# A change to a kernel

A Trainium2 kernel in raw Bass. Each change is traced through the code before it is run; then its result is given, and at the end why.

## The inputs

From the reference program:

~~~python
D_MODEL = 2048
BATCH = 1
SEQ = 256
DEPTH = 2
GRID_W = 64
CTX_LEN = 256
D_MLSTM = D_MODEL // 2
N_MLSTM_HEADS = 4
MLSTM_HEAD_DIM = D_MLSTM // N_MLSTM_HEADS
MLSTM_CHUNK = 64
QK_CONV = 3
N_DIR = 2
D_POOL = D_MODEL - D_MLSTM
POOL_WINDOWS = (2, 4, 8, 16)
N_POOL_GROUPS = len(POOL_WINDOWS)
POOL_GROUP_DIM = D_POOL // N_POOL_GROUPS
N_GATE = 2 * N_DIR * N_MLSTM_HEADS
N_IN_EVEN = 5 * D_MLSTM + N_GATE + 2 * D_POOL
EVEN_SPLITS = (D_MLSTM, 2 * D_MLSTM, 3 * D_MLSTM, 4 * D_MLSTM, 5 * D_MLSTM,
               5 * D_MLSTM + N_GATE, 5 * D_MLSTM + N_GATE + D_POOL)
D_SGU = D_MODEL
N_SGU_HEADS = 8
SGU_HEAD_DIM = D_SGU // N_SGU_HEADS
SGU_CHUNK = 128
N_IN_ODD = 3 * D_SGU
N_EVEN = (DEPTH + 1) // 2
N_ODD = DEPTH // 2
DEEPNORM_ALPHA = (2.0 * DEPTH) ** 0.25
DEEPNORM_BETA = (8.0 * DEPTH) ** -0.25
LN_EPS = 1e-5
DEPTH_2 = 1
PLE_DIM = 256
RMS_EPS = 1e-6
N_HEADS = 16
QK_NOPE_DIM = 128
QK_ROPE_DIM = 64
V_HEAD_DIM = 128
QK_HEAD_DIM = QK_NOPE_DIM + QK_ROPE_DIM
def setup_inputs(seed=0):
    out = dict(first_inputs(seed))
    for name, value in second_inputs(seed + 1).items():
        if name != "x":
            out[name + "_2"] = value
    return out
def setup_inputs(seed=0):
    import zlib
    import numpy as np
    out = dict(_drawn_inputs(seed))
    spreads = {}
    factors = {'ctx': 2.855,
     'conv_qk': 2.719,
     'b_igate': 64.0,
     'mh_norm_g': 5.963,
     'pool_scale': 4.221,
     'sgu_ln_g': 4.774,
     'sgu_ln_b': 7.933,
     'b_sp': 3.501,
     'b_gate_2': 8.0,
     'q_norm_2': 4.816,
     'kv_norm_2': 3.941,
     'b_rg_a_2': 64.0,
     'b_rg_x_2': 64.0,
     'ple_norm_2': 26.025,
     'conv_b_2': 5.63,
     'ffn_norm_2': 2.923}
    for name, (base, spread) in spreads.items():
        noise = np.random.default_rng([zlib.crc32(name.encode()), seed]).standard_normal(out[name].shape)
        drawn = base * np.exp(spread * noise) if base else spread * noise
        out[name] = __import__('jax').numpy.asarray(drawn.astype(out[name].dtype))
    for name, factor in factors.items():
        out[name] = (out[name] * factor).astype(out[name].dtype)
    return out
~~~

## The kernel

This version passes the check below. Parts that the changes do not touch are left out, as marked.

~~~python
from contextlib import ExitStack
import numpy as np
import concourse.bass as bass
from concourse import mybir
F32 = mybir.dt.float32
F32R = mybir.dt.float32r
U32 = mybir.dt.uint32
F16 = mybir.dt.float16
ALU = mybir.AluOpType
ACT = mybir.ActivationFunctionType
AX = mybir.AxisListType.X
P = 128
T = 256
D = 2048
KC = D // P
# ... lines 16 to 19 left out
TILES = 4
# ... lines 21 to 37 left out
VEC = [("ada_b", 96), ("pln_g", 32), ("pln_b", 32), ("conv_q", 24), ("conv_k", 24), ("mh_g", 8), ("pool_s", 8),
# ... lines 39 to 55 left out
STAGES = [
    ("first", "N" * 36, 1, 0, "D"),
# ... lines 58 to 66 left out
    ("out0", "NNP" * 6 + "NPNPNN", 1, 1, "D"),
    ("v1", "NNPNNPNNPNNP" * 2, 1, 1, "D"),
# ... lines 69 to 92 left out
K0 = {"o": 4, "zm": 8, "up": 12, "out0": 8, "z1": 8}
# ... lines 94 to 100 left out
def plan():
    u = n = p = td = ta = t = 0
    out = {}
    for name, pattern, iters, tiles, eng in STAGES:
        s = Stage()
        s.name, s.pattern, s.iters, s.tiles, s.eng = name, pattern, iters, tiles, eng
        s.u0, s.n0, s.p0, s.t0, s.td, s.ta = u, n, p, t, td, ta
# ... lines 108 to 122 left out
PLAN, N_UNITS, N_SPLIT = plan()
# ... lines 124 to 130 left out
TURNS = {"v1": BY_GROUP, "cc": BY_GROUP, "wo": LAST_GROUP, "pq": LAST_GROUP}
LO_DVE = {"v1": (1,), "cc": (1,)}
# ... lines 133 to 138 left out
def program(nc, A, out):
    with ExitStack() as ctx:
# ... lines 141 to 154 left out
        mod = fixed("mod", [P, 96, 2], F32)
# ... lines 156 to 168 left out
        bank = [ctx.enter_context(nc.psum_tensor(f"bank{i}", [P, 512], F32)) for i in range(8)]
        sems = {}
        def S(name):
            if name not in sems:
                sems[name] = ctx.enter_context(nc.semaphore(name))
            return sems[name]
        slot_loaded = [S(f"slot_loaded{i}") for i in range(RING)]
        hi_done, lo_done, half_done = S("hi_done"), S("lo_done"), S("half_done")
        plain_done = S("plain_done")
        tile_free = {"D": S("tile_free_dve"), "A": S("tile_free_act")}
        def V(name, i=0, n=1):
            return vec[:, VOFF[name] + i:VOFF[name] + i + n]
        def C(name, a=0, b=None):
            w = dict(CON)[name]
            return con[:, COFF[name] + a:COFF[name] + (w if b is None else b)]
# ... lines 184 to 190 left out
        xl = [zone("xl_hi", 0, [P, KC, T], F32R), zone("xl_lo", 16, [P, KC, T], F32R)]
# ... lines 192 to 225 left out
        accs = {"out0": acc3, "v1": acc4, "z1": acc5}
# ... lines 227 to 292 left out
        SPLITS = {
            "out0": (xl, y0, "y0_hi", 0, "y0_ready", 2),
            "v1": (xl, tx, "xm1_hi", 0, "xm1", 0), "out1": (yh, uu, "y1_hi", 0, "y1_ready", 2),
            "cc": (xl, rt, "n2_hi", 0, "n2", 0), "ro": (ry, yr, "ry_hi", 0, "ry_ready", 0),
# ... lines 297 to 300 left out
        def _(sp):
# ... lines 302 to 310 left out
            for s in ORDER:
                L = len(s.pattern)
                def load(u, pos, it, first):
                    uu_ = s.u0 + pos
                    if first:
# ... lines 316 to 335 left out
        def iterations(eng, s, body, mid=None, peel=0):
            if s.iters > 1:
                cuts = sorted({0, peel, s.iters - 1} | (set() if mid is None else {mid[0]}))
                for a, b in zip(cuts, cuts[1:]):
                    if mid is not None and a == mid[0]:
                        mid[1]()
                    if b - a == 1:
                        body(a, False)
                        continue
                    with eng.Fori(a, b) as it:
                        body(it, False)
            body(s.iters - 1, True)
        @block.gpsimd
        def _(pool):
# ... lines 350 to 358 left out
            for s in ORDER[1:]:
                if s.npi:
# ... lines 361 to 365 left out
                    def body(it, last):
# ... lines 367 to 381 left out
                    body(0, False)
                    if iters > 1:
                        with pool.Fori(1, iters) as it:
                            body(it, False)
# ... lines 386 to 388 left out
        def _(pe):
# ... lines 390 to 396 left out
            def two_units(s, mv):
                for j, g in TURNS[s.name]:
                    n, f = s.n0 + j, g // 2
                    b = (2 * n + f) % NBUF
                    if g % 2 == 0:
                        pe.wait_ge(lo_done, 2 * n + f + 1)
                    if j == 0:
                        moving_ready(s.name, g)
                    if g == 0:
                        pe.wait_ge(tile_free[s.eng], s.base + j + 1)
                    for k in range(GR * g, GR * (g + 1)):
                        for w, x in ((hb, 0), (hb, 1), (lb, 0)):
                            mm = pe.matmul(bank[(s.t0 + j) % TILES][:, 0:T], w[b][:, (k % 8) * P:(k % 8 + 1) * P],
                                           mv[x][:, k, :], start=(k == 0 and w is hb and x == 0),
                                           stop=(k == KC - 1 and w is lb))
                    if j == 0 and g % 2 == 1:
                        mm.then_inc(half_done, 1)
                    if j == 1 and g == NG - 1:
                        mm.then_inc(half_done, 2)
            def n_unit(s, movs, per_tile, it, j):
                n_tiles = s.tiles // len(movs)
                n = s.n0 + j + it * s.npi
                for f in range(2):
                    b = (2 * (s.n0 + j) + f) % NBUF
                    pe.wait_ge(lo_done, 2 * n + f + 1)
                    for i in range(8 * f, min(8 * f + 8, n_tiles * per_tile)):
                        t, k = i // per_tile, i % per_tile
                        if s.name == "pg" and j == 0 and k == 3 * GR:
                            ple_sums(0, 3)
                        if s.name in SPLITS and isinstance(it, int) and it == 0 and j == 0 and k % GR == 0:
                            moving_ready(s.name, k // GR)
                        tile = [(j * n_tiles + t) * len(movs) + m for m in range(len(movs))]
                        if k == 0:
                            pe.wait_ge(tile_free[s.eng], s.base + tile[-1] + 1 + it * (s.npi * s.tiles))
                        for w, x in ((hb, 0), (hb, 1), (lb, 0)):
                            for m, mv in enumerate(movs):
                                mm = pe.matmul(bank[(s.t0 + tile[m]) % TILES][:, 0:T],
                                               w[b][:, (i % 8) * P:(i % 8 + 1) * P], mv[x][:, k, :],
# ... lines 435 to 446 stand in the diff
                s = PLAN["o"]
                pe.wait_ge(tile_free["D"], TILES + s.td)
                for j in range(s.npi):
                    n = s.n0 + j
                    for f in range(2):
                        u = (2 * n + f) % NBUF
                        pe.wait_ge(lo_done, 2 * n + f + 1)
                        for q in range(2):
                            k = 4 * (j % 4) + 2 * f + q
                            for w_, x in ((hb, 0), (hb, 1), (lb, 0)):
                                for t in range(2):
                                    mm = pe.matmul(bank[(s.t0 + 2 * (j // 4) + t) % TILES][:],
                                                   xl[x][:, k, t * P:(t + 1) * P], w_[u][:, q * 512:(q + 1) * 512],
                                                   start=(k == 0 and w_ is hb and x == 0),
                                                   stop=(k == KC - 1 and w_ is lb))
                        mm.then_inc(half_done, 1)
            def run(name, movs=None, per_tile=KC, extra=None, mid=None, early=False):
                s = PLAN[name]
                if s.td and name not in ("wo", "pq"):
                    pe.wait_ge(tile_free["D"], TILES + s.td)
                if s.ta and not early:
                    pe.wait_ge(tile_free["A"], TILES + s.ta)
                def body(it, last):
                    j = 0
                    for pos, kind in enumerate(s.pattern):
                        if kind == "P":
                            continue
                        if name not in TURNS or j > 1:
                            n_unit(s, movs, per_tile, it, j)
                        elif j == 0:
                            two_units(s, movs[0])
                        if extra is not None:
                            extra(it, j)
                        j += 1
                iterations(pe, s, body, mid, 1 if name in SPLITS else 0)
# ... lines 482 to 502 left out
            def keep(n, b):
                for _ in range(n):
                    pe.matmul(bank[b][:, 0:T], ident, con[:, 0:T], start=True, stop=True, skip_group_check=True)
# ... lines 506 to 533 left out
            def both_sets(dst, w, b, i, mvs, k, first, last):
                for w_, x in ((w[0], 0), (w[0], 1), (w[1], 0)):
                    for m, mv in enumerate(mvs):
                        mm = pe.matmul(dst[:, m * T:(m + 1) * T], w_[b][:, (i % 8) * P:(i % 8 + 1) * P], mv[x][:, k, :],
                                       start=(first and w_ is w[0] and x == 0 and m == 0), stop=(last and w_ is w[1]),
# ... lines 539 to 542 left out
            for n, (kind, g, i) in enumerate(FIRST):
# ... lines 544 to 550 left out
                for f in range(2):
                    b = (2 * n + f) % NBUF
                    pe.wait_ge(lo_done, 2 * n + f + 1)
                    for i in range(8 * f, 8 * f + 8):
                        mm = both_sets(bank[i % 4], (hb, lb), b, i, (xl, xc), GR * g + i // 4,
# ... lines 556 to 558 left out
            for f in range(2):
                b = (2 * n + f) % NBUF
                pe.wait_ge(lo_done, 2 * n + f + 1)
                for i in range(8 * f, 8 * f + 8):
                    mm = both_sets(bank[7], (hb, lb), b, i, (xl, xc), i, i == 0, i == KC - 1)
# ... lines 564 to 577 left out
            run("v", [xl, xc], extra=lambda it, j: v_transposes(j + 1))
            ada_sum(0)
# ... lines 580 to 586 left out
            run("k", [xl, xc], extra=lambda it, j: v_transposes(j + 5) if j < 3 else None)
            ada_sum(1)
# ... lines 589 to 595 left out
            run("q", [xl])
            o_tokens()
            run("zm", [xl], early=True)
            run("up", [xl])
            ada_sum(2)
            run("zp", [xl])
# ... lines 602 to 631 left out
                pe.wait_ge(S("probs_ready"), i + 1)
                if i >= 2:
                    pe.wait_ge(S("h_half") if d == 0 else S("h_tok"), hd)
                for c in range(2):
                    tiles = ([0, 1, 2], [0, 1, 2, 3])[c] if d == 0 else ([0, 1, 3, 2], [0, 1, 3])[c]
                    for n, t in enumerate(tiles):
                        mm = pe.matmul(bank[2 * (i % 2) + c][:, 0:257], pt[i % 2][:, t, c * P:(c + 1) * P], vv[:, t, hd, :],
                                       start=(n == 0), stop=(n == len(tiles) - 1), skip_group_check=True)
                mm.then_inc(S("num_done"), 1)
            def turn_head(g):
                pe.wait_ge(S("head_norm"), g + 1)
                if g:
                    pe.wait_ge(S("head_y"), g)
                for c in range(2):
                    for t in range(2):
                        mm = pe.transpose(bank[4][:, c * T + t * P:c * T + (t + 1) * P], hk[:, g, t, c * P:(c + 1) * P],
                                          ident)
                mm.then_inc(S("h_turned"), 1)
            pe.wait_ge(S("qk_silu"), 2)
            pe.wait_ge(S("v_tok"), 8 + 1)
            pe.wait_ge(S("scan_in"), 2)
            pe.wait_ge(S("bc_kept"), NH)
            scores(0)
            pe.wait_ge(S("y0"), 2)
            prob_value(0)
            scores(1)
            prob_value(1)
            prob_value(2)
            scores(2)
            prob_value(3)
            prob_value(4)
            prob_value(5)
            scores(3)
            prob_value(6)
            turn_head(0)
# ... lines 667 to 677 stand in the diff
            feature_sum(sq1, bank[6][:, 0:T], "lnv_in", 1, "lnv_sum")
            run("u1", [xl])
            pe.wait_ge(S("v1_norm"), NG)
            for g in range(8):
                if g >= 2:
                    pe.wait_ge(S("v1_tok"), g - 1)
                for i in range(4):
                    j = 4 * g + i
                    mm = pe.transpose(bank[5 + g % 2][:, i * P:(i + 1) * P], vf[:, j % 16, (j // 16) * P:(j // 16 + 1) * P],
                                      ident)
                mm.then_inc(S("v1_tp"), 1)
            w = slot_wait("wsp")
            pe.wait_ge(S("v1_tok"), 8)
            for c in range(KC):
                b = bank[4 + c % 4]
                if c >= 4:
                    pe.wait_ge(S("sgu_read"), c - 3)
                for t in range(2):
                    mm = pe.matmul(b[:, t * P:(t + 1) * P], vt1[:, t, c * P:(c + 1) * P],
                                   w[:, (c // 2) * P:(c // 2 + 1) * P], start=True, stop=True, skip_group_check=True)
                mm.then_inc(S("sgu_done"), 1)
            run("z1", [xl])
            ada_sum(5)
            run("out1", [yh])
            acc_sum(bank[5][:, 0:T], 3, "ln1_sum")
            keep(5, 6)
            feature_sum(sq0, bank[6][:, 0:T], "ln1_in", 1, "ln1_sum")
            keep(20, 5)
            rot = con2[:, C2OFF["rot"]:C2OFF["rot"] + 128]
            def between_c(it, j):
                if j == 2:
                    feature_sum(rq, bank[7][:, 0:T], "rms_in", 1, "rms_sum")
                if j == 6:
                    feature_sum(csq[:, 0:4, :], bank[5][:, 0:T], "csq", 1, "c_sum")
# ... lines 712 to 714 left out
            run("cc", [xl], extra=between_c)
            keep(8, 6)
# ... lines 717 to 722 left out
            run("uk", [ckv], per_tile=4, extra=between_v)
# ... lines 724 to 740 left out
            run("uq", [cq], per_tile=6, extra=between_q)
# ... lines 742 to 789 left out
            run("xr", [xl], extra=lambda it, j: rnn_gates(j - 2) if j >= 2 else None)
            rnn_gates(KC - 2)
            rnn_gates(KC - 1)
            run("ga", [xl])
            run("yr", [xl])
            run("gr", [xl])
            run("ro", [ry])
            run("wo", [mt])
            run("pq", [ry], extra=lambda it, j: acc_sum(bank[7][:, 0:T], 4, "rms_sum") if j == 0 else None)
# ... lines 799 to 816 left out
            for r in range(2):
# ... lines 818 to 832 left out
                if r == 0:
                    with pe.Fori(0, 9) as it:
                        for j in range(4):
                            n_unit(s, [xl], KC, it, j)
                    gates_tp()
                    g = 0
                    for it in range(9, 16):
                        for j in range(4):
                            n_unit(s, [xl], KC, it, j)
# ... lines 842 to 844 left out
                else:
                    n_unit(s, [xl], KC, 0, 0)
                    pe.wait_ge(S("acc_used"), 2)
                    build(0, 0)
                    n_unit(s, [xl], KC, 0, 1)
                    n_unit(s, [xl], KC, 0, 2)
                    build(1, 1)
                    n_unit(s, [xl], KC, 0, 3)
                    with pe.Fori(1, 16) as it:
                        for j in range(4):
                            n_unit(s, [xl], KC, it, j)
# ... lines 856 to 858 left out
                last_bank = (PLAN[f"peer_u{r}"].t0 + I2 - 1) % TILES
# ... lines 860 to 862 left out
                def body(it, first, r=r, s=s, last_bank=last_bank):
                    for j in range(4):
                        n = s.n0 + j + it * 4
                        pe.wait_ge(S("wr_ready"), r * I2 + j + 1 + it * 4)
                        for f in range(2):
                            b = (2 * (s.n0 + j) + f) % NBUF
                            pe.wait_ge(lo_done, 2 * n + f + 1)
                            for c in range(8):
                                cc = 8 * f + c
                                if first and j == 0 and cc == 2 * last_bank:
                                    pe.wait_ge(tile_free["A"], TILES + s.ta)
                                o = bank[cc // 2][:, (cc % 2) * T:(cc % 2 + 1) * T]
                                for w_, x in ((hb, 0), (hb, 1), (lb, 0)):
                                    mm = pe.matmul(o, w_[b][:, c * P:(c + 1) * P], wr[j % 2][:, x, :],
                                                   start=(first and j == 0 and cc % 2 == 0 and w_ is hb and x == 0),
                                                   stop=False, skip_group_check=True)
                            mm.then_inc(half_done, 1)
                body(0, True)
                with pe.Fori(1, s.iters) as it:
                    body(it, False)
# ... lines 883 to 885 left out
            for j in range(2):
                for f in range(2):
# ... lines 888 to 891 left out
                    for t in range(4):
# ... lines 893 to 895 left out
                        for k in range(2):
                            for w, x in ((hb, 0), (hb, 1), (lb, 0)):
                                mm = pe.matmul(pp_tile(i),
                                               w[b][:, (2 * t + k) * P:(2 * t + k + 1) * P], pt_r[:, x, k, :],
                                               start=(k == 0 and w is hb and x == 0), stop=(k == 1 and w is lb),
# ... lines 901 to 907 left out
            run("pg", [xc], extra=pg_extra, early=True)
            acc_sum(bank[7][:, 0:T], 5, "rms_sum")
        @block.scalar
        def _(act):
# ... lines 912 to 918 left out
            def ahead(s, j, it, last):
# ... lines 920 to 924 left out
                elif not last:
                    u = s.u0 + s.npos[0]
                    hi(n, (u % RING, u // RING + 1 + (it + 1) * (L // RING), s.n0 + s.npi))
                else:
                    u = first_n_after(s)
                    if u is not None :
# ... lines 931 to 942 left out
            def run(name, evac=None, first=(), mid=None, table=None, led=False):
                s = PLAN[name]
                if table is not None:
                    act.preload_act_table(table)
                def body(it, last):
                    for j in range(s.npi):
                        if j or not led:
                            ahead(s, j, it, last)
                        if evac is not None:
                            act.wait_ge(half_done, NBUF + 2 * (s.n0 + j + it * s.npi) + 2)
                            i = j + it * s.npi
                            evac(i, bank[(s.t0 + j) % TILES][:, 0:T]).then_inc(tile_free["A"], 1)
                        if first and isinstance(it, int) and it == 0 and j < len(first):
                            first[j]()
                iterations(act, s, body, mid, 1 if first else 0)
# ... lines 958 to 966 left out
            s0 = PLAN["first"]
            def ada_row(b):
                act.activation(arow[:, b, :], bank[4 + b][0:4, :], ACT.Copy).then_inc(S("ada_rows"), 1)
            def x_hi(g):
                for m, (pair, src) in enumerate(((xl, tl_), (xc, tc_))):
# ... lines 972 to 999 left out
            run("k", first=(alpha_x,))
# ... lines 1001 to 1007 left out
            for j in range(s.npi):
                ahead(s, j, 0, True)
                if j % 4 == 3:
                    act.wait_ge(half_done, NBUF + 2 * (s.n0 + j) + 2)
                    for t in range(2):
                        for q in range(2):
                            act.activation(sigo[:, t, j // 4 * 2 + q, :],
                                           bank[(s.t0 + 2 * (j // 4) + t) % TILES][:, q * T:(q + 1) * T], ACT.Sigmoid
# ... lines 1016 to 1040 left out
            def y_hi(g):
                act.wait_ge(S("y0"), g + 1)
                act.activation(flat(xl[0][:, g * GR:(g + 1) * GR, :]), flat(y0[:, g * GR:(g + 1) * GR, :]), ACT.Copy
# ... lines 1044 to 1062 left out
            run("out0")
            ahead(PLAN["v1"], 0, 0, False)
            by_group(sq0, h, ACT.Square, "ln0_c", 0, "ln0_in")
            root(rstd[:])
            by_group(xl[0], tx, ACT.Copy, "xm1_tmp", 0, "xm1_hi")
            run("v1", led=True)
# ... lines 1069 to 1079 left out
            by_group(xl[0], rt, ACT.Copy, "rms_t", 0, "n2_hi")
# ... lines 1081 to 1089 left out
            run("cc", first=(none, lambda: by_group(rq, h, ACT.Square, "h_ready", 0, "rms_in"),
                             lambda: root(rstd1[:]), none, none, lambda: c_square(1, 0, 4, 0), none, none, lambda: root(rstd[:]),
                                           lambda: c_hi(1, 0, 4, 0)), led=True)
            run("uk", first=(lambda: c_square(2, 5, 11, 4), none, lambda: root(rstd[:]),
# ... lines 1094 to 1111 left out
            def n1_hi(g):
                act.wait_ge(S("n1_t"), g + 1)
                act.activation(flat(xl[0][:, g * GR:(g + 1) * GR, :]), flat(n1[:, g * GR:(g + 1) * GR, :]), ACT.Copy
                               ).then_inc(S("n1_hi"), 1)
            run("ao", first=(none, none, none, lambda: n1_hi(0), none, none, lambda: n1_hi(1), none, none,
# ... lines 1117 to 1120 left out
            def rnn_sigmoids(c):
                act.wait_ge(S("rg_done"), c + 1)
                b = bank[5 + c % 2]
                act.activation(b[:, 0:T], b[:, 0:T], ACT.Sigmoid, bias=V("b_ra", c))
                act.activation(b[:, T:2 * T], b[:, T:2 * T], ACT.Sigmoid, bias=V("b_rx", c)).then_inc(S("rg_r"), 1)
# ... lines 1126 to 1143 left out
            def gate_bias(i):
                return V("b_gate", i) if isinstance(i, int) else vec[:, bass.ds(VOFF["b_gate"] + i, 1)]
            s = PLAN["ga"]
            for j in range(s.npi):
# ... lines 1148 to 1155 left out
                ps = bank[(s.t0 + j) % TILES][:, 0:T]
                act.activation(ps, ps, ACT.Sigmoid, bias=V("b_gate", j)).then_inc(S("ga_gate"), 1)
# ... lines 1158 to 1170 left out
            def pu_hi(g):
                group_hi(xl[0], n2, "pu_t", "pu_hi", g)
            run("ro", first=(none,) * 5 + (lambda: mix_hi(0), none, none, none, lambda: mix_hi(1), none, none, none,
# ... lines 1174 to 1176 left out
            run("wo", first=(none,) * 5 + (lambda: x2_hi(0), none, none, none, lambda: x2_hi(1), none, none, none,
# ... lines 1178 to 1180 left out
            run("pq", first=(none, lambda: rms(2), none, none, lambda: pu_hi(0), none, none, lambda: pu_hi(1), none, none,
# ... lines 1182 to 1190 left out
            for r in range(2):
# ... lines 1192 to 1195 left out
                def u_plain(it, s=s):
                    for j in range(4):
                        ahead(s, j, it, False)
                        act.wait_ge(half_done, NBUF + 2 * (s.n0 + j + it * 4) + 2)
                        act.activation(at_chunk(W, j + it * 4), bank[(s.t0 + j) % TILES][:, 0:T],
                                       ACT.Gelu_apprx_tanh).then_inc(tile_free["A"], 1)
                def u_beside(it, j, s=s, r=r):
# ... lines 1203 to 1206 left out
                    ps = bank[(s.t0 + j) % TILES]
# ... lines 1208 to 1225 left out
                def v_body(it, last, r=r, s=s):
                    for j in range(4):
                        act.wait_ge(half_done, NBUF + 2 * (s.n0 + j + it * 4) - 2)
                        if last and j == 3:
# ... lines 1230 to 1232 left out
                        ahead(s, j, it, last)
# ... lines 1234 to 1265 left out
            def ple_gate(j):
                act.wait_ge(S("ple_scaled"), j + 1)
                ps = bank[(s.t0 + j) % TILES][:, 0:T]
# ... lines 1269 to 1280 left out
        def _(dve):
            seq_sem = S("dve_seq")
            seq = [0, 0]
            def go(ins):
                seq[0] += 1
                return ins.then_inc(seq_sem, 1)
            def sync():
                dve.wait_ge(seq_sem, seq[1] + seq[0])
            def chunks(body, name=None):
                for c in range(KC):
                    body(c)
                    if name is not None and c % GR == GR - 1:
                        event(name)
            def loop(n, per, body):
                if n == 1:
                    body(0)
                    return
                start = seq[0]
                with dve.Fori(0, n) as it:
                    seq[1] = it * per
                    body(it)
# ... lines 1302 to 1317 left out
            def ada_start(b):
                if b in (1, 2):
                    dve.wait_ge(S("ada_sum"), b)
                go(dve.memset((acc, acc, acc, acc3, acc4, acc5)[b][:], 0.0)); sync()
            def ada_only(name):
                s = PLAN[name]
                def body(it):
                    for j in range(s.npi):
                        ada(s, j, it)
                loop(s.iters, 0, body)
            def run(name, evac, per=0, after=None):
                s = PLAN[name]
                def body(it):
                    for j in range(s.npi):
                        ada(s, j, it)
                        for tl in range(s.tiles):
                            f = 1
                            if s.tiles > 2 or name == "uq":
                                f = ((tl + 1) * PER_TILE[name] - 1) // 8
                            if tl == 0 or s.tiles > 2 or name == "uq":
                                dve.wait_ge(half_done, NBUF + 2 * (s.n0 + j + it * s.npi) + f + 1)
                            i = j * s.tiles + tl + it * (s.npi * s.tiles)
                            evac(i, bank[(s.t0 + j * s.tiles + tl) % TILES][:, 0:T], j * s.tiles + tl
                                 ).then_inc(tile_free["D"], 1)
                        if after is not None and j in after:
                            after[j]()
                loop(s.iters, per, body)
            def at(t, i, a=None, b=None):
                w = t.shape[2]
                a, b = 0 if a is None else a, w if b is None else b
# ... lines 1348 to 1350 left out
            def vcol(name, i):
                return V(name, i) if isinstance(i, int) else vec[:, bass.ds(VOFF[name] + i, 1)]
            def mcol(i, s):
                return mod[:, i, s:s + 1] if isinstance(i, int) else \
                    mod[:, bass.ds(i, 1), s:s + 1].rearrange("p a s -> p (a s)")
            def lo(pair, src, hi_name, value, done):
                dve.wait_ge(S(hi_name), value)
                dve.tensor_tensor(pair[1], src, pair[0].bitcast(F32), ALU.subtract).then_inc(S(done), 1)
            def lo_group(name, g):
                pair, src, hi_name, before, done, n = SPLITS[name]
                dve.wait_ge(S(hi_name), before + g + 1)
                dve.tensor_tensor(group(pair[1], g), group(src, g), group(pair[0], g).bitcast(F32), ALU.subtract
                                  ).then_inc(S(done + "_dve"), 1)
            def lo_rest(name):
                for g in range(SPLITS[name][5], NG):
                    lo_group(name, g)
            def unit_lo(name, j):
                s = PLAN[name]
                n = s.n0 + j
                if j - 1 not in LO_DVE[name]:
                    dve.wait_ge(lo_done, 2 * n)
                for f in range(2):
                    b = (2 * n + f) % NBUF
                    dve.wait_ge(hi_done, 2 * n + f + 1)
                    dve.tensor_tensor(lb[b][:], ring[(s.u0 + s.npos[j]) % RING][:, f * HALF:(f + 1) * HALF],
                                      hb[b][:].bitcast(F32), ALU.subtract).then_inc(lo_done, 1)
            def log1p(z, w, w2, acc):
                go(dve.tensor_scalar(w, z, 2.0, None, ALU.add)); sync()
                go(dve.reciprocal(w, w)); sync()
                go(dve.tensor_tensor(w, w, z, ALU.mult)); sync()
                go(dve.tensor_tensor(w2, w, w, ALU.mult)); sync()
                go(dve.tensor_scalar(acc, w2, 1.0 / 15, None, ALU.mult)); sync()
                for k in range(6, 0, -1):
                    go(dve.scalar_tensor_tensor(acc, acc, 1.0 / (2 * k + 1), w2, ALU.add, ALU.mult)); sync()
                go(dve.scalar_tensor_tensor(acc, acc, 1.0, w, ALU.add, ALU.mult)); sync()
                go(dve.tensor_scalar(acc, acc, 2.0, None, ALU.mult)); sync()
            def inv_sqrt(dst, total, n, eps):
                go(dve.tensor_scalar(dst, total, 1.0 / n, eps, ALU.mult, ALU.add))
                event("var_ready")
                dve.wait_ge(S("root_done"), events["var_ready"])
# ... lines 1391 to 1397 stand in the diff
                                             ALU.mult, ALU.add).then_inc(S(centred), 1)
                dve.wait_ge(S(centred), NG)
                if meanwhile is not None:
                    meanwhile()
# ... lines 1402 to 1407 stand in the diff
                    event(name)
                    if behind is not None and g:
                        lo_group(behind, g - 1)
                if behind is not None:
                    lo_group(behind, NG - 1)
            def acc_start():
                go(dve.memset(hacc[:], 0.0)); sync()
            def add_acc(x, s, i):
                dve.wait_ge(tile_free["D"], TILES + s.td + i)
                return dve.tensor_tensor(hacc[:], hacc[:], x, ALU.add)
            def add_square(x, s, i):
                sync()
                dve.wait_ge(tile_free["D"], TILES + s.td + i)
                go(dve.tensor_tensor(hsq[:], x, x, ALU.mult)); sync()
                return dve.tensor_tensor(hacc[:], hacc[:], hsq[:], ALU.add)
            def acc_done(s):
                dve.wait_ge(tile_free["D"], TILES + s.td + s.npi * s.iters * s.tiles)
                event("h_acc")
            def event(name):
                sync()
                dve.memset(tick[:], 0.0).then_inc(S(name), 1)
                dve.wait_ge(S(name), events.setdefault(name, 0) + 1)
                events[name] += 1
            events = {}
            for i, (sem_, n) in enumerate(((half_done, NBUF), (tile_free["D"], TILES), (tile_free["A"], TILES),
                                           (S("v_tok"), 1), (S("g_done"), 2), (S("g_used"), 2),
                                           (S("init"), 1))):
                dve.memset(rstd[:, i:i + 1], 0.0).then_inc(sem_, n)
            dve.wait_ge(S("cond_ready"), 2)
            dve.tensor_tensor(ch[:, :, 2:4], cond[:], ch[:, :, 0:2].bitcast(F32), ALU.subtract).then_inc(S("cond_lo"), 1)
            def modulated(g):
                dve.wait_ge(S("ada_cols"), g + 1)
                if g == 0:
                    dve.wait_ge(S("vec_in"), 16)
                for b, first, one in ((0, 16, 1.0), (1, 0, 0.0)):
                    cols = bank[6][:, 16 * b:16 * b + 16].rearrange("p (c s) -> p c s", s=4)
                    part = mod[:, first + GR * g:first + GR * (g + 1), :]
                    bias = V("ada_b", first + GR * g, GR).unsqueeze(2).to_broadcast([P, GR, 2])
# ... lines 1446 to 1454 left out
            def x_lo(g):
                for m, (pair, src) in enumerate(((xl, tl_), (xc, tc_))):
# ... lines 1457 to 1473 left out
            ada_start(0)
# ... lines 1475 to 1491 left out
            def v_step(j):
# ... lines 1493 to 1495 left out
                for m in range(2):
                    dve.tensor_copy(vst[:, j, m, :], bank[(sv.t0 + 2 * j + m) % TILES][:, 0:T]
# ... lines 1498 to 1536 left out
            def k_body(it):
                for j in range(s.npi):
                    ada(s, j, it)
                    dve.wait_ge(half_done, NBUF + 2 * (s.n0 + j + it * s.npi) + 2)
                    for m in range(2):
                        conv3("conv_k", kk, it * s.npi + j, bank[(s.t0 + 2 * j + m) % TILES][:, 0:T], T - m * T
# ... lines 1543 to 1545 left out
            ada_start(1)
# ... lines 1547 to 1549 left out
            ada_start(2)
# ... lines 1551 to 1559 left out
            dve.wait_ge(S("ada_sum"), 3)
            go(dve.tensor_tensor(mod[:, 32:48, 0], bank[4][:, 96:112], V("ada_b", 32, KC), ALU.add))
            go(dve.tensor_tensor(mod[:, 48:64, 0], bank[4][:, 80:96], V("ada_b", 48, KC), ALU.add))
            go(dve.scalar_tensor_tensor(mod[:, 64:80, 0], bank[4][:, 64:80], 1.0, V("ada_b", 64, KC), ALU.add, ALU.add))
# ... lines 1564 to 1582 left out
            for c in range(8):
                go(dve.scalar_tensor_tensor(silp[:, c, :], bank[c // 2][:, (c % 2) * T:(c % 2 + 1) * T],
                                            V("pool_s", c), silp[:, c, :], ALU.mult, ALU.mult))
# ... lines 1586 to 1644 left out
            def head_y(g):
                dve.wait_ge(S("h_turned"), g + 1)
                for c in range(2):
                    go(dve.scalar_tensor_tensor(silm[:, 2 * g + c, :], bank[4][:, c * T:(c + 1) * T], V("mh_g", 2 * g + c),
# ... lines 1649 to 1654 left out
            h_math(0)
            probs(2)
            probs(3)
            h_math(1)
            h_math(2)
            head_stats(0)
            probs(4)
            h_math(3)
            probs(5)
            h_math(4)
            head_stats(1)
            h_math(5)
            head_stats(2)
            probs(6)
            head_norm(0)
            probs(7)
            head_norm(1)
            h_math(6)
            head_norm(2)
            head_y(0)
            h_math(7)
            head_y(1)
            head_stats(3)
            head_y(2)
            head_norm(3)
            head_y(3)
            lo_rest("out0")
            dve.wait_ge(S("ax0"), 1)
            def residual(name, col):
                s = PLAN[name]
                acc_start()
                def evac(i, ps, _):
                    go(dve.scalar_tensor_tensor(at(h, i), ps, mcol(col + i, 0), at(h, i), ALU.mult, ALU.add)); sync()
                    return add_acc(at(h, i), s, i)
                run(name, evac, per=4)
# ... lines 1690 to 1711 stand in the diff
                return dve.tensor_copy(at(vf, i), ps)
            run("v1", v1_evac, per=0, after={c: (lambda c=c: scaled_h(c)) for c in range(KC)})
            acc_done(PLAN["v1"])
            def body(c):
                go(dve.tensor_scalar(vf[:, c, :], vf[:, c, :], V("sgu_g", c), V("sgu_b", c), ALU.mult, ALU.add))
            layer_norm(vf, (bank[5], bank[6]), "lnv_sum", "lnv_c", body, "v1_norm")
            for g in range(8):
                dve.wait_ge(S("v1_tp"), g + 1)
                dve.tensor_copy(vt1[:, g // 4, (g % 4) * 512:(g % 4 + 1) * 512], bank[5 + g % 2][:]
                                ).then_inc(S("v1_tok"), 1)
            slot_sp = ring[PLAN["wsp"].u0 % RING]
            dve.wait_ge(tile_free["A"], TILES + PLAN["z1"].ta)
            for c in range(KC):
                b_sp = slot_sp[:, HALF + (c // 2) * P:HALF + (c // 2 + 1) * P]
                dve.wait_ge(S("sgu_done"), c + 1)
                dve.tensor_tensor(vst1[:, c % 2, :].rearrange("p (n t) -> p n t", n=2),
                                  bank[4 + c % 4][:, 0:T].rearrange("p (n t) -> p n t", n=2), bc(b_sp, 2), ALU.add
                                  ).then_inc(S("sgu_read") if c < KC - 1 else plain_done, 1)
                if c < KC - 1:
                    dve.wait_ge(S("sgu_read"), c + 1)
                else:
                    dve.wait_ge(plain_done, PLAN["wsp"].p0 + 1)
                go(dve.tensor_tensor(uu[:, c, :], uu[:, c, :], vst1[:, c % 2, :], ALU.mult))
            sync()
            go(dve.tensor_copy(acc5[:], acc4[:])); sync()
            s = PLAN["z1"]
            for g in range(NG):
                for j in range(GR * g, GR * (g + 1)):
                    ada(s, j, 0)
                dve.wait_ge(tile_free["A"], TILES + PLAN["z1"].ta + GR * (g + 1))
# ... lines 1742 to 1748 stand in the diff
                go(dve.tensor_tensor(mod[:, 64:80, 0], V("pln_g", 16, KC), V("attn_n", 0, KC), ALU.mult))
                go(dve.tensor_tensor(mod[:, 48:64, 0], V("pln_b", 16, KC), V("attn_n", 0, KC), ALU.mult))
            def body(c):
                go(dve.tensor_scalar(rt[:, c, :], h[:, c, :], mcol(64 + c, 0), mcol(48 + c, 0), ALU.mult, ALU.add))
            sync()
            cc_vectors()
            layer_norm(h, (bank[5], bank[6]), "ln1_sum", "ln1_c", body, "rms_t", lambda: unit_lo("cc", 1), "cc")
            for c in range(KC):
                go(dve.tensor_scalar(h[:, c, :], h[:, c, :], V("pln_g", 16 + c), V("pln_b", 16 + c), ALU.mult, ALU.add))
                if c % GR == GR - 1:
                    event("h_ready")
            def normed(i, g, dst, name):
                dve.wait_ge(S("rms_sum"), i)
                inv_sqrt(rstd[:], bank[7][:, 0:T], D, RMS_EPS)
                def body(c):
                    go(dve.scalar_tensor_tensor(at(dst, c), at(h, c), vcol(g, c), rstd[:], ALU.mult, ALU.mult))
                chunks(body, name)
            dve.wait_ge(S("rms_sum"), 1)
            inv_sqrt(rstd1[:], bank[7][:, 0:T], D, RMS_EPS)
            assert events["var_ready"] == VAR_RMS1
            def c2(name):
                return con2[:, C2OFF[name]:C2OFF[name] + dict(CON2)[name]]
            def c_ready(n):
                dve.wait_ge(tile_free["D"], TILES + PLAN["cc"].td + n)
                event("c_evac")
            def c_norm(i, bk, a, n, name):
                dve.wait_ge(S("c_sum"), i)
                inv_sqrt(rstd[:], bk[:, 0:T], n * P, RMS_EPS)
                for c in range(n):
                    go(dve.scalar_tensor_tensor(cr[:, a + c, :], cr[:, a + c, :], V(name, c), rstd[:],
                                                ALU.mult, ALU.mult))
                event("c_norm")
            def c_lo(i, a, n, dst):
                lo([cn[0][:, dst:dst + n, :], cn[1][:, dst:dst + n, :]], cr[:, a:a + n, :], "cn_hi", i, "cn_ready")
# ... lines 1783 to 1849 left out
            go(dve.scalar_tensor_tensor(lam_s[:], V("lam", 0, KC), -1.0, V("lam", 0, KC), ALU.mult, ALU.max))
# ... lines 1851 to 1860 left out
            def n1_make(g):
                for c in range(g * GR, (g + 1) * GR):
                    go(dve.scalar_tensor_tensor(n1[:, c, :], h[:, c, :], V("attn_n", c), rstd1[:], ALU.mult, ALU.mult))
                event("n1_t")
            def n1_lo(g):
                lo([group(xl[0], g), group(xl[1], g)], group(n1, g), "n1_hi", g + 1, "n1_ready")
# ... lines 1867 to 1881 left out
            go(dve.tensor_scalar(s1, V("lam", 0, KC), -1.0, 0.0, ALU.mult, ALU.max)); sync()
# ... lines 1883 to 1945 left out
            def add_h(i, ps, _):
                go(dve.tensor_tensor(ps, ps, at(h, i), ALU.add)); sync()
                go(dve.tensor_scalar(at(h, i), ps, 1.0, None, ALU.mult))
                go(dve.tensor_scalar(at(x2, i), ps, V("ffn_n", i), None, ALU.mult)); sync()
# ... lines 1950 to 1960 left out
            def n2_make(g):
                for c in range(g * GR, (g + 1) * GR):
                    go(dve.scalar_tensor_tensor(n2[:, c, :], h[:, c, :], V("ffn_n", c), rstd[:], ALU.mult, ALU.mult))
                event("pu_t")
            def n2_lo(g):
                lo([group(xl[0], g), group(xl[1], g)], group(n2, g), "pu_hi", g + 1, "pu_ready")
# ... lines 1967 to 2052 left out
            for r in range(2):
# ... lines 2054 to 2079 left out
                def u_gate(u, built, n, r=r, s=s):
# ... lines 2081 to 2086 left out
                    dve.tensor_tensor(w_, bank[(s.t0 + u) % TILES][:, 0:built * TG], w_, ALU.mult
# ... lines 2088 to 2123 left out
                for b in range(8):
                    go(dve.tensor_tensor(flat(h[:, 2 * b:2 * b + 2, :]), flat(h[:, 2 * b:2 * b + 2, :]), bank[b][:],
                                         ALU.add))
                    if r == 1 and b % 2:
                        sync()
                        for c in range(2 * b - 2, 2 * b + 2):
                            go(dve.tensor_scalar(rt[:, c, :], h[:, c, :], V("ple_n", c), None, ALU.mult))
# ... lines 2131 to 2182 left out
def layout(a):
    f = np.float32
    w = np.zeros((N_UNITS, P, UNIT), f)
    def put(name, ns, ps=None):
        s = PLAN[name]
        if ns is not None:
            at = [s.u0 + it * len(s.pattern) + p for it in range(s.iters) for p in s.npos]
            w[at[:len(ns)], :, :ns.shape[2]] = ns
        if ps is not None:
# ... lines 2192 to 2205 left out
    put("first", lead)
# ... lines 2207 to 2221 left out
    put("out0", units(np.concatenate([w0[m:], w0[:m]])), ada[4, 8:16])
    wo = a["w_in_odd"][0]
    put("u1", units(wo[:, 0:D]))
    put("v1", units(wo[:, D:2 * D]), ada[5, 0:8])
# ... lines 2226 to 2260 left out
    v = {"ada_b": a["ada_b"], "pln_g": a["post_ln_g"], "pln_b": a["post_ln_b"],
# ... lines 2262 to 2285 left out
~~~

## The check

Each version is built for the chip and then run in the instruction-level simulator with its race detector on. The run must end, and the outputs must be finite and agree with the reference within bounds. A version can fail by a data race, a semaphore race, a deadlock, NaN or inf, wrong values, a read of memory that it has not written, or a refusal by the build. The simulator fills memory that was never written with NaN and refuses most reads of bytes that still belong to an earlier tile. The race detector takes semaphore waits and drains, with what follows from them, as order. Queue order serves between TensorE's matmuls and transposes, except in the row-tile case below; on another engine it does not order a compute instruction's write after an earlier compute instruction's read, whatever the distance. It also counts as data races, when nothing orders them, two engines on one PSUM bank and 32-partition quadrant, reads included; two matmuls from different row tiles of one tiling mode into one bank and quadrant; and two Pool instructions in which different Q7 cores both read or both write the same 16 partitions, the cores being counted from each operand's start partition. A wait on an engine's compute instruction covers its earlier compute instructions. Most reads of SBUF or PSUM bytes last written under another tensor's name are refused, padding included.

## Change 1, to the kernel above

~~~diff
--- before.py
+++ after.py
@@ -435,12 +435,12 @@
                                                start=(k == 0 and w is hb and x == 0),
                                                stop=(k == per_tile - 1 and w is lb))
                     mm.then_inc(half_done, 1)
-            def ada_sum(b):
+            def ada_sum(b, first=0, last=KC):
                 name, n = (("v", 8), ("k", 16), ("up", 4), ("out0", 8), ("v1", 8), ("z1", 8))[b]
                 pe.wait_ge(plain_done, PLAN[name].p0 + n)
                 a = accs.get(name, acc)
-                for c in range(KC):
-                    mm = pe.matmul(bank[4][:, 64 + b * KC + c:65 + b * KC + c], a[:, c * P:(c + 1) * P],
+                for c in range(first, last):
+                    mm = pe.matmul(bank[7 if first else 4][:, 64 + b * KC + c:65 + b * KC + c], a[:, c * P:(c + 1) * P],
                                    ones[:, 0:1], start=True, stop=True, skip_group_check=True)
                 mm.then_inc(S("ada_sum"), 1)
             def o_tokens():
@@ -667,11 +667,12 @@
             prob_value(7)
             for g in range(1, NH):
                 turn_head(g)
-            run("out0", [xl], extra=lambda it, j: ada_sum(3) if j == 14 else None)
+            run("out0", [xl])
             acc_sum(bank[5][:, 0:T], 1, "ln0_sum")
-            keep(5, 6)
+            ada_sum(3, 0, 8)
             feature_sum(sq0, bank[6][:, 0:T], "ln0_in", 1, "ln0_sum")
-            keep(20, 7)
+            ada_sum(3, 8, KC)
+            keep(15, (PLAN["v1"].t0 + 3) % TILES)
             run("v1", [xl])
             acc_sum(bank[5][:, 0:T], 2, "lnv_sum")
             keep(5, 6)
@@ -1391,7 +1392,7 @@
                 go(dve.reciprocal(dst, dst)); sync()
             def group(t, g):
                 return t[:, g * GR:(g + 1) * GR, :]
-            def layer_norm(x, total, sum_sem, centred, each, name, meanwhile=None, behind=None):
+            def layer_norm(x, total, sum_sem, centred, each, name, meanwhile=None, behind=None, amid=None):
                 dve.wait_ge(S(sum_sem), 1)
                 for g in range(NG):
                     dve.scalar_tensor_tensor(group(x, g), bc(total[0][:, 0:T], GR), -1.0 / D, group(x, g),
@@ -1402,6 +1403,8 @@
                 dve.wait_ge(S(sum_sem), 2)
                 inv_sqrt(rstd[:], total[1][:, 0:T], D, LN_EPS)
                 for g in range(NG):
+                    if amid is not None and g == 2:
+                        amid()
                     go(dve.tensor_tensor(group(x, g), group(x, g), bc(rstd[:], GR), ALU.mult)); sync()
                     for c in range(g * GR, (g + 1) * GR):
                         each(c)
@@ -1690,22 +1693,28 @@
                 acc_done(s)
             ada_start(3)
             residual("out0", 32)
-            dve.wait_ge(S("ada_sum"), 4)
-            go(dve.tensor_tensor(mod[:, 64:80, 0], bank[4][:, 112:128], mod[:, 64:80, 0], ALU.add)); sync()
-            go(dve.tensor_tensor(mod[:, 64:80, 1], mod[:, 64:80, 0], V("pln_g", 0, KC), ALU.mult))
-            go(dve.tensor_tensor(mod[:, 48:64, 1], mod[:, 64:80, 0], V("pln_b", 0, KC), ALU.mult)); sync()
-            go(dve.tensor_tensor(mod[:, 48:64, 1], mod[:, 48:64, 1], mod[:, 48:64, 0], ALU.add)); sync()
+            def ln0_mod(i):
+                a, b = 8 * i, 8 * i + 8
+                dve.wait_ge(S("ada_sum"), 4 + i)
+                go(dve.tensor_tensor(mod[:, 64 + a:64 + b, 0], bank[7 if i else 4][:, 112 + a:112 + b], mod[:, 64 + a:64 + b, 0], ALU.add))
+                sync()
+                go(dve.tensor_tensor(mod[:, 64 + a:64 + b, 1], mod[:, 64 + a:64 + b, 0], V("pln_g", a, 8), ALU.mult))
+                go(dve.tensor_tensor(mod[:, 48 + a:48 + b, 1], mod[:, 64 + a:64 + b, 0], V("pln_b", a, 8), ALU.mult)); sync()
+                go(dve.tensor_tensor(mod[:, 48 + a:48 + b, 1], mod[:, 48 + a:48 + b, 1], mod[:, 48 + a:48 + b, 0], ALU.add))
+                sync()
             def body(c):
                 go(dve.tensor_scalar(tx[:, c, :], h[:, c, :], mcol(64 + c, 1), mcol(48 + c, 1), ALU.mult, ALU.add))
             def v1_start():
-                ada_start(4)
                 acc_start()
                 unit_lo("v1", 1)
-            layer_norm(h, (bank[5], bank[6]), "ln0_sum", "ln0_c", body, "xm1_tmp", v1_start, "v1")
+                ln0_mod(0)
+            layer_norm(h, (bank[5], bank[6]), "ln0_sum", "ln0_c", body, "xm1_tmp", v1_start, "v1",
+                       lambda: ln0_mod(1))
             go(dve.tensor_scalar(mod[:, 64:80, 0], V("pln_g", 0, KC), ALPHA, None, ALU.mult))
             go(dve.tensor_scalar(mod[:, 48:64, 0], V("pln_b", 0, KC), ALPHA, None, ALU.mult)); sync()
             def scaled_h(c):
                 go(dve.tensor_scalar(h[:, c, :], h[:, c, :], mcol(64 + c, 0), mcol(48 + c, 0), ALU.mult, ALU.add))
+            ada_start(4)
             def v1_evac(i, ps, _):
                 sync()
                 go(dve.tensor_tensor(hacc[:], ps, hacc[:], ALU.add))
@@ -1742,7 +1751,7 @@
                 go(dve.tensor_tensor(group(uu, g), group(uu, g), group(zz, g), ALU.mult))
                 event("y1")
             lo_rest("out1")
-            dve.wait_ge(S("ada_sum"), 5)
+            dve.wait_ge(S("ada_sum"), 6)
             go(dve.tensor_tensor(mod[:, 80:96, 0], bank[4][:, 144:160], V("ada_b", 80, KC), ALU.add)); sync()
             residual("out1", 80)
             def cc_vectors():
~~~

### Trace

1. The hunks, in order.
- H1: `ada_sum` gains `first, last`. It writes `bank[7 if first else 4]`, columns `64+b*16+c`, and increments `ada_sum` once per call.
- H2 (PE): `ada_sum(3)` leaves the `out0` extra. `ada_sum(3,0,8)` replaces `keep(5, 6)`. `ada_sum(3,8,16)` follows `feature_sum`. `keep(20, 7)` becomes `keep(15, (v1.t0+3) % 4)`.
- H3, H4: `layer_norm` gains `amid`, called at g == 2 before that group's multiply.
- H5 (DVE): the mod update is split into `ln0_mod(0)` (in `v1_start`) and `ln0_mod(1)` (amid). `ada_start(4)` moves from `v1_start` to after the layer norm.
- H6: the DVE wait before reading `bank[4][:, 144:160]` goes from `ada_sum` 5 to 6.

2. Count of `ada_sum`. Before the change the calls were b=0→1, 1→2, 2→3, 3→4, and b=5 last. The old wait of 5 reads columns 144:160 = 64+5·16, which is b=5. So b=5 gave value 5, and no `ada_sum(4)` call exists; `acc5` is seeded by `tensor_copy(acc5[:], acc4[:])`. After the change: (3,0,8)→4, (3,8,16)→5, b=5→6. `ln0_mod(i)` waits `4 + i`, H6 waits 6. `ada_start` waits only for b in (1, 2). The counts agree with the new waits.

3. Can different increments meet a wait? All increments come from PE matmuls. The Trainium skill, TensorE: Matmul & The Clock Gate, states that matmuls start and end in program order. Values 4, 5 and 6 each have one producer.

4. Columns. `ada_sum(3,0,8)` writes bank4 112..119, and `ln0_mod(0)` reads `bank[4][:, 112:120]`. `ada_sum(3,8,16)` writes bank7 120..127, and `ln0_mod(1)` reads `bank[7][:, 120:128]`. Each read is covered by a write under the same tensor name. Every matmul has `start=True`. The Trainium skill, PSUM — Partial Sum Buffer, states that this flag clears bits, not data, so earlier columns keep their values. Each DVE op has one PSUM input, in fp32.

5. Input `acc3`. `ada_sum` still waits `plain_done ≥ out0.p0 + 8`. The pattern `"NNP"*6 + "NPNPNN"` holds 8 P units. The call now sits later than j == 14, so that wait is met without a cycle.

6. Bank 4, write side. Earlier DVE reads are `head_y` (0:512) and the mod lines at 64:112. PE passes `acc_sum(..., 1, ...)`; its body is left out. Independently of it, PE in `run("out0")` waited `tile_free["D"]` values raised by `out0` evacs, which follow `head_y(3)` on DVE. A wait on an engine's compute instruction covers its earlier compute instructions, so the write is ordered.

7. Bank 4, read side. Does PE write bank 4 while `ln0_mod(0)` reads it? The second half goes to bank 7, which avoids that. After it come `keep` (a bank 0–3), `v1` (banks 0–3), `acc_sum` on 5, `feature_sum` on 6. The next printed bank 4 write is the SGU matmul after `v1_tok ≥ 8`, a DVE count far behind `ln0_mod(0)`. During the read PE runs `feature_sum` into bank 6, a different bank.

8. Bank 7, write side. The old `keep(20, 7)` stood at the same PE position and wrote the same bank; the ordering comes from PE's `tile_free["D"]` waits in `out0`, which cover all DVE reads before those evacs. The printed DVE code between `residual("out0")` and amid has no bank 7 access. ACT's printed lines from `run("out0")` to `run("v1")` have none either.

9. Bank 7, read side. `ln0_mod(1)` waits value 5. With `keep` moved off bank 7, no printed PE write hits it until `feature_sum(rq, bank[7]…)` in `cc`, after many DVE waits. One line between `keep(5, 6)` and `feature_sum(sq1…)` is printed as context only and shows no bank 7 use.

10. The new `keep` bank. `out0` has 18+... N units: 6·2 + 4 = 16, one tile each, so `v1.t0 % 4 = out0.t0 % 4` if the stages are adjacent, as printed. Correction to the fragment "18+": the count is 16. Bank `(v1.t0+3)%4` is therefore the bank of `out0` tile 15, the last one DVE evacuates. Is that read ordered before `keep`? `evac` reads `ps` in a `go(...)`, then `sync()`, then `add_acc`. `acc_done` waits for all 16 tiles and fires `h_acc`. PE's `ada_sum(3,0,8)` alone would not cover it. `feature_sum(sq0, …, "ln0_in", 1, …)` takes ACT's squares, which depend on `ln0_c`, raised by DVE in `layer_norm` after `residual`. The wait lines of `acc_sum` and `feature_sum` are left out, but bank 5 sums `hacc` of all 16 tiles in passing code, so PE is behind tile 15's evac. The suspicion closes on that data dependence.

11. `keep` against `v1`. `v1` tile j=3 writes that bank later with `start=(k == 0 …)`, in PE order, and DVE reads it after `half_done`. Tiles 0 and 1 use `t0` and `t0+1`, other banks. Both writes are full-array matmuls.

12. Deadlock around `ln0_mod(0)`. DVE waits 4 inside `meanwhile`. PE issues `ada_sum(3,0,8)` right after `acc_sum`, before the `ln0_in` wait, so it needs nothing from that DVE point. `unit_lo("v1", 1)` precedes it with unchanged waits.

13. Deadlock around `ln0_mod(1)`. Value 5 follows `feature_sum`, which DVE already awaited by `wait_ge(S(sum_sem), 2)`. `ada_sum(3,8,16)` stands before `run("v1")`, so it does not need `xm1`.

14. Use of mod. GR is 4 and NG is 4 (`g // 2` gives the half, `KC = 16`). Groups 0, 1 use c = 0..7: `mcol(64+c,1)`, `mcol(48+c,1)` from `ln0_mod(0)`, which ends in `sync()`. Groups 2, 3 use c = 8..15, written by amid at g == 2, also ending in `sync()`. Inside `ln0_mod` each read-after-write has a `sync()`; the two middle ops write disjoint ranges. The later overwrite of `mod[:, 64:80, 0]` follows the `event(name)` syncs. The arithmetic per column is unchanged: `V("pln_g", a, 8)` matches `64+a`.

15. `ada_start(4)` moved. It memsets `acc4`, then `sync()`, before DVE's `run("v1")`. The body of `ada` is left out; it is defined on DVE and called in `run`, after the memset. `unit_lo` touches `lb`, `ring`, `hb` only. `acc4` is the sixth-list entry index 4. Its zone definition is left out. If it overlays an earlier buffer, a later memset only adds distance from earlier readers.

16. Sequence counter. `out0` and `v1` have iters 1, so `loop` calls `body(0)` without `Fori`; the added `go` and `sync` calls are static and `seq[0]` tracks them.

17. Removed blocks. `keep(5, 6)` and `keep(20, 7)` held no waits. The removed DVE wait for 4 is replaced inside `ln0_mod(0)`. Before that, `layer_norm` reads bank 5 only, while PE writes bank 4; while DVE reads bank 6 in `inv_sqrt`, PE writes bank 7 and a bank 0–3.

18. Weighing. No fault is found. The riskiest new access is `keep(15, …)` into the bank of `out0` tile 15, closed by `acc_done` → `event("h_acc")` ahead of `acc_sum`, and again by the `ln0_in` chain in `feature_sum`. The forecast is a pass.

Verdict before the run: it passes the check (chance of passing: 85 in 100).

### Result

The version passed the check. It also gave the right result on a Trainium2 chip.

## Why change 1 passed

A near version failed with a data race:

~~~text
PsumBankConflict: PSUM bank conflict (core 0): PE WRITE(bank4) and the earlier DVE READ(bank4) both use PSUM bank 4, partitions 0-31, and nothing orders them: the earlier instruction is DVE instruction #572 and engine PE is only synchronized with DVE instructions through #568.
Prior Instruction I-28390 : DVE TensorTensor wait:S[ada_sum]>=4 out=[dt.float32@mod_64_set+128:[[192, 128], [2, 8]]] in=[dt.float32@bank4_set+112:[[512, 128], [1, 8]], dt.float32@mod_64_set+128:[[192, 128], [2, 8]]] op=AluOpType.add  update:S[dve_seq]++1
[cut]
~~~

From that version to this one:

~~~diff
--- before.py
+++ after.py
@@ -441,5 +441,5 @@
                 a = accs.get(name, acc)
                 for c in range(first, last):
-                    mm = pe.matmul(bank[4][:, 64 + b * KC + c:65 + b * KC + c], a[:, c * P:(c + 1) * P],
+                    mm = pe.matmul(bank[7 if first else 4][:, 64 + b * KC + c:65 + b * KC + c], a[:, c * P:(c + 1) * P],
                                    ones[:, 0:1], start=True, stop=True, skip_group_check=True)
                 mm.then_inc(S("ada_sum"), 1)
@@ -673,5 +673,5 @@
             feature_sum(sq0, bank[6][:, 0:T], "ln0_in", 1, "ln0_sum")
             ada_sum(3, 8, KC)
-            keep(15, 7)
+            keep(15, (PLAN["v1"].t0 + 3) % TILES)
             run("v1", [xl])
             acc_sum(bank[5][:, 0:T], 2, "lnv_sum")
@@ -1697,5 +1697,5 @@
                 a, b = 8 * i, 8 * i + 8
                 dve.wait_ge(S("ada_sum"), 4 + i)
-                go(dve.tensor_tensor(mod[:, 64 + a:64 + b, 0], bank[4][:, 112 + a:112 + b], mod[:, 64 + a:64 + b, 0], ALU.add))
+                go(dve.tensor_tensor(mod[:, 64 + a:64 + b, 0], bank[7 if i else 4][:, 112 + a:112 + b], mod[:, 64 + a:64 + b, 0], ALU.add))
                 sync()
                 go(dve.tensor_tensor(mod[:, 64 + a:64 + b, 1], mod[:, 64 + a:64 + b, 0], V("pln_g", a, 8), ALU.mult))
~~~

The weak place is the split of `ada_sum(3)` into two halves with a DVE read between them. DVE reads the first half in `ln0_mod(0)`, after `wait_ge(S(centred), NG)`. PE issues `ada_sum(3, 8, KC)` after `feature_sum(sq0, …, "ln0_in", …)`, whose wait likely reaches DVE only through the `ln0_c` ops that precede that read. No printed wait orders the second half after it.

The near version kept both halves in bank 4. The message names the DVE side: I-28390, waiting `ada_sum>=4`, reading 8 columns at `bank4_set+112`, which is `ln0_mod(0)`. It is DVE #572, and PE is synchronized only through #568. The PE instruction is cut; it is likely the first matmul of `ada_sum(3, 8, KC)`, column 120. The columns are disjoint, 112..119 against 120..127.

The rule comes from the check and from the Trainium skill, PSUM — Partial Sum Buffer, which agree with the message: two engines on one bank and quadrant collide, even on disjoint columns.

`bank[7 if first else 4]` keeps it right, matched by `bank[7 if i else 4]` in the read. `keep` also leaves bank 7: `keep(15, 7)` would write there, unordered, while `ln0_mod(1)` reads (not run). In the kernel before the change, all 16 bank 4 writes of `ada_sum(3)` preceded `dve.wait_ge(S("ada_sum"), 4)`.

The trace in hindsight. The forecast was right. Step 7 decided it: the second half goes to bank 7, away from the `ln0_mod(0)` read. Step 9 covered `keep` leaving bank 7.

Step 9 is false in "no printed PE write hits it until" `cc`: the SGU matmuls write `bank[4 + c % 4]`, which is bank 7 at c = 3, 7, 11 and 15. They come after `pe.wait_ge(S("v1_tok"), 8)`, a DVE count behind `ln0_mod(1)`, so the conclusion stands. Step 9 is also false in "One line between": in the printed code `feature_sum(sq1, …)` directly follows `keep(5, 6)`. Step 15 is loosely worded in "sixth-list entry index 4": `acc4` is at index 4, the fifth of six entries. Step 18 ranked `keep` as riskiest; the near run points at the bank 4 pair.

Steps 10, 14 and 15 rested on left-out lines: `acc_sum`, `feature_sum`, `GR`, `ada`, the `acc4` zone. The pass settles the `keep` ordering and the moved `ada_start(4)` for the race detector; the chip run gave right values.

To carry over. When a TensorE write to PSUM is split in two and another engine reads the first part in between, check that the second part uses another bank or waits on that read; disjoint columns of one bank and quadrant do not suffice. Check too that filler matmuls such as `keep` stay off the bank being read.
